# Closing expert groups: five output totals held open in PSUM, the sixth added through the gate bank

A Trainium2 kernel in raw Bass, reviewed for correctness before it was run.

## The reference

~~~python
import jax, jax.numpy as jnp
from jax import lax
import numpy as np
D_MODEL = 1024
BATCH = 1
SEQ = 128
DEPTH = 1
DEC_BATCH = 1
DEC_SEQ = 256
PAST_LEN = 128
GRID_W = 64
POOL_WIDTH = 512
POOL_GROUPS = 4
POOL_GROUP_DIM = POOL_WIDTH // POOL_GROUPS
POOL_WINDOWS = (2, 4, 8, 16)
MLSTM_HEADS = 4
MLSTM_HEAD_DIM = 128
MLSTM_WIDTH = MLSTM_HEADS * MLSTM_HEAD_DIM
MIX_WIDTH = POOL_WIDTH + MLSTM_WIDTH
N_DIR = 2
GATE_COLS = N_DIR * 2 * MLSTM_HEADS
IN_COLS = POOL_WIDTH + 4 * MLSTM_WIDTH + GATE_COLS
CHUNK = 64
N_EXPERTS = 64
TOP_K = 6
N_EXPERT_GROUPS = 8
TOPK_GROUPS = 4
EXPERT_DIM = 256
SHARED_DIM = 256
ROUTED_SCALE = 2.5
N_MOD = 6
EPS = 1e-6
kernel_name = "hybrid_pool_mlstm_moe_flow_step"
def rmsnorm(x, g):
    xf = x.astype(jnp.float32)
    y = xf * lax.rsqrt(jnp.mean(xf * xf, axis=-1, keepdims=True) + EPS)
    return y * g.astype(jnp.float32)
def box_mean(x, w, axis):
    n = x.shape[axis]
    xf = x.astype(jnp.float32)
    pad = [(0, 0)] * x.ndim
    pad[axis] = (1, 0)
    cs = jnp.pad(jnp.cumsum(xf, axis=axis), pad)
    idx = jnp.arange(n)
    lo = jnp.clip(idx - w // 2, 0, n)
    hi = jnp.clip(idx + w - w // 2, 0, n)
    s = jnp.take(cs, hi, axis=axis) - jnp.take(cs, lo, axis=axis)
    shape = [1] * x.ndim
    shape[axis] = n
    cnt = (hi - lo).astype(jnp.float32).reshape(shape)
    return s / cnt
def pool_mixer(u, w_pool, pool_scale, grid):
    B, T, _ = u.shape
    ug = u.astype(jnp.float32).reshape(B, T, POOL_GROUPS, POOL_GROUP_DIM)
    diffs = []
    for g, w in enumerate(POOL_WINDOWS):
        xg = ug[:, :, g, :]
        if grid:
            rows = T // GRID_W
            x2 = xg.reshape(B, rows, GRID_W, POOL_GROUP_DIM)
            mean = box_mean(box_mean(x2, w, 1), w, 2).reshape(B, T, POOL_GROUP_DIM)
        else:
            mean = box_mean(xg, w, 1)
        diffs.append(mean - xg)
    d = jnp.stack(diffs, axis=2)
    y = jnp.einsum("btgc,gce->btge", d, w_pool).reshape(B, T, POOL_WIDTH)
    return y * pool_scale
def mlstm_scan(q, k, v, log_i, log_f, C0, n0, m0):
    B, H, T, Dh = q.shape
    nc = T // CHUNK
    def chunks(a):
        return jnp.moveaxis(a.reshape(a.shape[:2] + (nc, CHUNK) + a.shape[3:]), 2, 0)
    causal = jnp.tril(jnp.ones((CHUNK, CHUNK), dtype=bool))
    def step(carry, xs):
        C, n, m = carry
        qc, kc, vc, ai, lf = xs
        b = jnp.cumsum(lf, axis=-1)
        d_intra = jnp.where(causal, b[..., :, None] - b[..., None, :] + ai[..., None, :], -jnp.inf)
        m_inter = b + m[..., None]
        m_t = jnp.maximum(m_inter, jnp.max(d_intra, axis=-1))
        w_inter = jnp.exp(m_inter - m_t)
        p = jnp.exp(d_intra - m_t[..., None]) * jnp.einsum("bhtd,bhsd->bhts", qc, kc)
        num = w_inter[..., None] * jnp.einsum("bhtd,bhde->bhte", qc, C) + jnp.einsum("bhts,bhse->bhte", p, vc)
        den = w_inter * jnp.einsum("bhtd,bhd->bht", qc, n) + jnp.sum(p, axis=-1)
        h = num / jnp.maximum(jnp.abs(den), jnp.exp(-m_t))[..., None]
        b_last = b[..., -1]
        g = b_last[..., None] - b + ai
        m_new = jnp.maximum(b_last + m, jnp.max(g, axis=-1))
        w_c = jnp.exp(b_last + m - m_new)
        kw = jnp.exp(g - m_new[..., None])[..., None] * kc
        C_new = w_c[..., None, None] * C + jnp.einsum("bhsd,bhse->bhde", kw, vc)
        n_new = w_c[..., None] * n + jnp.sum(kw, axis=2)
        return (C_new, n_new, m_new), h
    carry0 = (C0.astype(jnp.float32), n0.astype(jnp.float32), m0.astype(jnp.float32))
    (C, n, m), h = lax.scan(step, carry0, (chunks(q), chunks(k), chunks(v), chunks(log_i), chunks(log_f)))
    h = jnp.moveaxis(h, 0, 2).reshape(B, H, T, Dh)
    return h, C, n, m
def mlstm_mixer(q, k, v, o, gate_pre, b_gate, C0, n0, m0):
    B, T, _ = q.shape
    def heads(a):
        return a.astype(jnp.float32).reshape(B, T, MLSTM_HEADS, MLSTM_HEAD_DIM).transpose(0, 2, 1, 3)
    qh = heads(q)
    kh = heads(k) * (MLSTM_HEAD_DIM ** -0.5)
    vh = heads(v)
    pre = gate_pre.astype(jnp.float32).reshape(B, T, N_DIR, 2, MLSTM_HEADS) + b_gate.astype(jnp.float32)
    pre = pre.transpose(0, 2, 3, 4, 1)
    log_i = pre[:, :, 0]
    log_f = jax.nn.log_sigmoid(pre[:, :, 1])
    h_f, Cf, nf, mf = mlstm_scan(qh, kh, vh, log_i[:, 0], log_f[:, 0], C0[:, 0], n0[:, 0], m0[:, 0])
    rev = lambda a: jnp.flip(a, axis=2)
    h_b, Cb, nb, mb = mlstm_scan(rev(qh), rev(kh), rev(vh), rev(log_i[:, 1]), rev(log_f[:, 1]),
                                 C0[:, 1], n0[:, 1], m0[:, 1])
    h = (h_f + rev(h_b)).transpose(0, 2, 1, 3).reshape(B, T, MLSTM_WIDTH)
    y = jax.nn.sigmoid(o.astype(jnp.float32)) * h
    return y, jnp.stack([Cf, Cb], axis=1), jnp.stack([nf, nb], axis=1), jnp.stack([mf, mb], axis=1)
def moe(h, w_router, b_router, w_expert_gu, w_expert_down, w_shared_gu, w_shared_down):
    T = h.shape[0]
    s = jax.nn.sigmoid(jnp.einsum("td,de->te", h, w_router.astype(jnp.float32)))
    biased = s + b_router.astype(jnp.float32)
    grouped = biased.reshape(T, N_EXPERT_GROUPS, N_EXPERTS // N_EXPERT_GROUPS)
    gscore = jnp.sum(lax.top_k(grouped, 2)[0], axis=-1)
    _, gidx = lax.top_k(gscore, TOPK_GROUPS)
    gmask = jnp.sum(jax.nn.one_hot(gidx, N_EXPERT_GROUPS, dtype=jnp.float32), axis=1)
    emask = jnp.repeat(gmask, N_EXPERTS // N_EXPERT_GROUPS, axis=1)
    masked = jnp.where(emask > 0, biased, -jnp.inf)
    _, eidx = lax.top_k(masked, TOP_K)
    sel = jnp.take_along_axis(s, eidx, axis=-1)
    wts = sel / jnp.sum(sel, axis=-1, keepdims=True) * ROUTED_SCALE
    combine = jnp.sum(jax.nn.one_hot(eidx, N_EXPERTS, dtype=jnp.float32) * wts[..., None], axis=1)
    gu = jnp.einsum("td,edf->tef", h, w_expert_gu)
    act = jax.nn.silu(gu[..., :EXPERT_DIM]) * gu[..., EXPERT_DIM:] * combine[..., None]
    routed = jnp.einsum("tef,efd->td", act, w_expert_down)
    gs = h @ w_shared_gu
    shared = (jax.nn.silu(gs[..., :SHARED_DIM]) * gs[..., SHARED_DIM:]) @ w_shared_down
    return routed + shared
def layer(x, mod, grid, C0, n0, m0, g_pre_mix, w_in, b_gate, w_pool, pool_scale, w_out, g_post_mix,
          g_pre_ffn, w_router, b_router, w_expert_gu, w_expert_down, w_shared_gu, w_shared_down, g_post_ffn):
    B, T, D = x.shape
    shift_a, scale_a, gate_a, shift_f, scale_f, gate_f = [mod[:, i][:, None, :] for i in range(N_MOD)]
    h = rmsnorm(x, g_pre_mix) * (1.0 + scale_a) + shift_a
    z = h @ w_in
    u = z[..., :POOL_WIDTH]
    o0 = POOL_WIDTH
    q = z[..., o0:o0 + MLSTM_WIDTH]
    k = z[..., o0 + MLSTM_WIDTH:o0 + 2 * MLSTM_WIDTH]
    v = z[..., o0 + 2 * MLSTM_WIDTH:o0 + 3 * MLSTM_WIDTH]
    o = z[..., o0 + 3 * MLSTM_WIDTH:o0 + 4 * MLSTM_WIDTH]
    gate_pre = z[..., o0 + 4 * MLSTM_WIDTH:]
    y_pool = pool_mixer(u, w_pool, pool_scale, grid)
    y_ml, C, n, m = mlstm_mixer(q, k, v, o, gate_pre, b_gate, C0, n0, m0)
    mix = jnp.concatenate([y_pool, y_ml], axis=-1) @ w_out
    x = x + gate_a * rmsnorm(mix, g_post_mix)
    h = rmsnorm(x, g_pre_ffn) * (1.0 + scale_f) + shift_f
    f = moe(h.reshape(B * T, D), w_router, b_router, w_expert_gu, w_expert_down,
            w_shared_gu, w_shared_down).reshape(B, T, D)
    x = x + gate_f * rmsnorm(f, g_post_ffn)
    return x, C, n, m
def setup_inputs(seed: int = 0) -> dict:
    key = jax.random.key(seed)
    ks = jax.random.split(key, 26)
    D = D_MODEL
    H, Dh = MLSTM_HEADS, MLSTM_HEAD_DIM
    def nrm(k, shape, s):
        return jax.random.normal(k, shape, jnp.float32) * s
    def gain(k):
        return 1.0 + nrm(k, (DEPTH, D), 0.05)
    b_i = nrm(ks[0], (DEPTH, N_DIR, 1, H), 0.1)
    b_f = 3.0 + 3.0 * jax.random.uniform(ks[1], (DEPTH, N_DIR, 1, H), jnp.float32)
    return {
        "x_prompt": nrm(ks[2], (BATCH, SEQ, D), 1.0),
        "x_sample": nrm(ks[3], (DEC_BATCH, DEC_SEQ, D), 1.0),
        "state_C": nrm(ks[4], (DEC_BATCH, DEPTH, N_DIR, H, Dh, Dh), 0.3),
        "state_n": nrm(ks[5], (DEC_BATCH, DEPTH, N_DIR, H, Dh), 0.3),
        "state_m": nrm(ks[6], (DEC_BATCH, DEPTH, N_DIR, H), 1.0),
        "c": nrm(ks[7], (DEC_BATCH, D), 1.0),
        "c_ctx": nrm(ks[8], (D,), 1.0),
        "w_ada": nrm(ks[9], (DEPTH, D, N_MOD * D), 0.5 * D ** -0.5),
        "b_ada": nrm(ks[10], (DEPTH, N_MOD * D), 0.1),
        "g_pre_mix": gain(ks[11]),
        "w_in": nrm(ks[12], (DEPTH, D, IN_COLS), D ** -0.5),
        "b_gate": jnp.concatenate([b_i, b_f], axis=2),
        "w_pool": nrm(ks[13], (DEPTH, POOL_GROUPS, POOL_GROUP_DIM, POOL_GROUP_DIM), POOL_GROUP_DIM ** -0.5),
        "pool_scale": 1.0 + nrm(ks[14], (DEPTH, POOL_WIDTH), 0.1),
        "w_out": nrm(ks[15], (DEPTH, MIX_WIDTH, D), MIX_WIDTH ** -0.5),
        "g_post_mix": gain(ks[16]),
        "g_pre_ffn": gain(ks[17]),
        "w_router": nrm(ks[18], (DEPTH, D, N_EXPERTS), D ** -0.5),
        "b_router": nrm(ks[19], (DEPTH, N_EXPERTS), 0.01),
        "w_expert_gu": nrm(ks[20], (DEPTH, N_EXPERTS, D, 2 * EXPERT_DIM), D ** -0.5),
        "w_expert_down": nrm(ks[21], (DEPTH, N_EXPERTS, EXPERT_DIM, D), EXPERT_DIM ** -0.5),
        "w_shared_gu": nrm(ks[22], (DEPTH, D, 2 * SHARED_DIM), D ** -0.5),
        "w_shared_down": nrm(ks[23], (DEPTH, SHARED_DIM, D), SHARED_DIM ** -0.5),
        "g_post_ffn": gain(ks[24]),
    }
def reference(x_prompt, x_sample, state_C, state_n, state_m, c, c_ctx, w_ada, b_ada, g_pre_mix, w_in,
              b_gate, w_pool, pool_scale, w_out, g_post_mix, g_pre_ffn, w_router, b_router, w_expert_gu,
              w_expert_down, w_shared_gu, w_shared_down, g_post_ffn):
    B_ctx = x_prompt.shape[0]
    B_lat = x_sample.shape[0]
    xp = x_prompt.astype(jnp.float32)
    xs = x_sample.astype(jnp.float32)
    zC = jnp.zeros((B_ctx, N_DIR, MLSTM_HEADS, MLSTM_HEAD_DIM, MLSTM_HEAD_DIM), jnp.float32)
    zn = jnp.zeros((B_ctx, N_DIR, MLSTM_HEADS, MLSTM_HEAD_DIM), jnp.float32)
    zm = jnp.zeros((B_ctx, N_DIR, MLSTM_HEADS), jnp.float32)
    new_C, new_n, new_m = [], [], []
    for l in range(DEPTH):
        wts = (g_pre_mix[l], w_in[l], b_gate[l], w_pool[l], pool_scale[l], w_out[l], g_post_mix[l],
               g_pre_ffn[l], w_router[l], b_router[l], w_expert_gu[l], w_expert_down[l],
               w_shared_gu[l], w_shared_down[l], g_post_ffn[l])
        mod_ctx = (jax.nn.silu(c_ctx.astype(jnp.float32)) @ w_ada[l] + b_ada[l]).reshape(1, N_MOD, D_MODEL)
        mod_lat = (jax.nn.silu(c.astype(jnp.float32)) @ w_ada[l] + b_ada[l]).reshape(B_lat, N_MOD, D_MODEL)
        xp, Cc, nc_, mc = layer(xp, mod_ctx, False, zC, zn, zm, *wts)
        new_C.append(Cc)
        new_n.append(nc_)
        new_m.append(mc)
        xs, _, _, _ = layer(xs, mod_lat, True, state_C[:, l], state_n[:, l], state_m[:, l], *wts)
    new_state_C = jnp.stack(new_C, axis=1)
    new_state_n = jnp.stack(new_n, axis=1)
    new_state_m = jnp.stack(new_m, axis=1)
    return (xp, xs, new_state_C, new_state_n, new_state_m)
_drawn_inputs = setup_inputs
def setup_inputs(seed=0):
    import zlib
    import numpy as np
    out = dict(_drawn_inputs(seed))
    spreads = {}
    factors = {'g_post_ffn': 4.048}
    for name, (base, spread) in spreads.items():
        noise = np.random.default_rng([zlib.crc32(name.encode()), seed]).standard_normal(out[name].shape)
        drawn = base * np.exp(spread * noise) if base else spread * noise
        out[name] = __import__('jax').numpy.asarray(drawn.astype(out[name].dtype))
    for name, factor in factors.items():
        out[name] = (out[name] * factor).astype(out[name].dtype)
    return out
~~~

## The kernel before

This version passed the check below.

Parts that the change does not touch are left out, as marked.

~~~python
from contextlib import ExitStack
import numpy as np
import concourse.bass as bass
from concourse import mybir
P = 128
D = 1024
NC = D // P
T_CTX, T_LAT = 128, 256
T = T_CTX + T_LAT
NT = T // P
GRID_W = 64
WINDOWS = (2, 4, 8, 16)
H = 4
DH = 128
DV = DH + 1
MW = H * DH
NE = 64
NG = 8
TOPK = 6
TOPG = 4
F = 256
CAP = 64
EPS = 1e-6
ROUTED_SCALE = 2.5
NEG = -1e30
BIG = 1e30
FAR = 4096.0
BLOCK = 32
SLOTS = 5
PSLOTS = 4
RING = 8
BATCH = 4
FIXED = 6
TRIPLES = 3
SINGLES = 23
FIRST_SINGLE = NE - SINGLES
ROUNDS = -(-(T - BLOCK) // CAP)
N_OVER = (T * TOPK) // (BLOCK + 1) + 1
N_OVER += -N_OVER % 4
N_TAB = NE + N_OVER + 2
OVER_PAIRS = N_OVER // 2
LIFT = float(1 << 20)
# ... lines 43 to 73 left out
PLAN = plan()
GROUPS = len(PLAN)
LOADS = [r for g in PLAN for r, _, _ in g]
BATCHES = [[0, 1, 2]] + [list(range(k, min(k + BATCH, GROUPS))) for k in range(3, GROUPS, BATCH)]
NB = len(BATCHES)
BATCH_OF = [(b, j) for b, groups in enumerate(BATCHES) for j in range(len(groups))]
ENDS = [groups[-1] + 1 for groups in BATCHES]
# ... lines 81 to 84 left out
ALU = mybir.AluOpType
ACT = mybir.ActivationFunctionType
AX = mybir.AxisListType
C_IDENT = 0
C_TRI = C_IDENT + P
C_ONES = C_TRI + P
C_MASK = C_ONES + P
C_IOTA = C_MASK + 2 * P
C_RANK = C_IOTA + P
C_INDEX = C_RANK + 1
C_ROUND = C_INDEX + 1
C_KEY = C_ROUND + ROUNDS
C_END = C_KEY + NE
# ... lines 98 to 135 left out
def build_layer(nc, t_in, t_out):
    with ExitStack() as ctx:
# ... lines 138 to 150 left out
        def sem(name):
            return ctx.enter_context(nc.semaphore(name))
# ... lines 153 to 195 left out
        BC = region(24576)
        Z = region(49152)
# ... lines 198 to 264 left out
        R = BC
# ... lines 266 to 291 left out
        psum = ctx.enter_context(nc.psum_tensor("psum", [P, 8 * 512], F32))
# ... lines 293 to 348 left out
        mod_dram = nc.dram_tensor("mod_rows", [2, 12, 512], F32).ap()
        first_half_done, gated_ready = sem("first_half_done"), sem("gated_ready")
        CLOSING = [(0, 1), (5, 6), (2, 3)]
        TOTAL_BANK = [0, 1, 4, 5, 6, 7]
        x_dram = nc.dram_tensor("x_mid", [P, NT, D], F32).ap()
        def rows_to_dram(engine, m, first, end, semaphore):
            engine.dma_start(mod_dram[m, first:end, :].rearrange("i (j x) -> j i x", j=4), modrow[m:m + 97:32, first:end, :])\
                .then_inc(semaphore, 16)
        def row_from_dram(engine, dst, m, first, semaphore):
            engine.dma_start(dst, mod_dram[m:m + 1, first:first + 2, :].rearrange("m i x -> m (i x)").broadcast_to([P, D]))\
                .then_inc(semaphore, 16)
# ... lines 360 to 366 left out
        COL = {"u": 0, "q": MW, "k": 2 * MW, "v": 3 * MW, "o": 4 * MW}
        order = ["a0", "a2", "q", "a1", "a3", "a4", "a5", "k", "v", "a6", "a7", "o", "u", "a8", "a9",
                 "w0", "w1", "a10", "a11", "s"]
        chunk = {name: i for i, name in enumerate(order)}
        PRE = len(order) // PSLOTS
        assert len(order) % PSLOTS == 0 and chunk["s"] % PSLOTS == PSLOTS - 1
# ... lines 373 to 389 left out
        z_units = ([("q", i) for i in range(H)] + [("k", i) for i in range(H)] + [("v", i) for i in range(NT)]
                   + [("o", i) for i in range(NT)] + [("u", i) for i in range(NT)])
        by_act = [n for n, (w, _) in enumerate(z_units) if w in "qkou"]
        by_dve = [n for n, (w, _) in enumerate(z_units) if w == "v"]
        ends = {n: w for n, (w, _) in enumerate(z_units) if n + 1 == len(z_units) or z_units[n + 1][0] != w}
        def wait_chunk(engine, name):
            engine.wait_ge(gu_used[chunk[name] % PSLOTS], chunk[name] // PSLOTS + 1)
# ... lines 397 to 401 left out
        def z_bank(n):
            w, i = z_units[n]
            return (1, 2, 0, 7)[i] if w == "q" else 2 + i
        def before(n):
            same = [m for m in range(n) if z_bank(m) == z_bank(n)]
            return same[-1] if same else None
        SPLIT = [(w, half) for w in ("q", "k", "v", "o", "u", "w0", "w1") for half in range(2)]
        PARTS = ((0, 2), (2, 4), (4, 6), (6, 8))
        ON_ACT = (3, 7)
# ... lines 411 to 424 left out
        LAST_HALF = SPLIT.index(("w1", 1))
        LAST_CUT = 6
# ... lines 427 to 435 left out
        SH_BANK = [0, 2, 4]
        STEPS = 9
# ... lines 438 to 445 left out
        def products(t, n):
            h, d = divmod(n, 2)
            row = H * d + h
            if n >= 1:
                t.wait_ge(c_ready, n)
            for i in range(1, NT):
                ins = t.matmul(bank(7, DV * (i - 1), DV * i), qT[:, h, P * i:P * i + P], c0n[:, row, :],
                               start=True, stop=True)
            t.wait_ge(kw_ready, n + 1)
            t.matmul(bank(7, 2 * DV, 3 * DV), kw[n % 2][:, :], v1[:, 0, h, :], start=True, stop=True).then_inc(state_done, 1)
            t.wait_ge(p_ready, n + 1)
            if n >= 1:
                t.wait_ge(pv_read, 2 * n)
            pt = p_t[n % 2]
            bl = blocks(d)
            for qs in range(NT):
                mine = [b for b in range(4) if bl[b][1] == qs]
                for b in mine:
                    ins = t.matmul(bank(6, DV * qs, DV * (qs + 1)), pt[:, b, :], v1[:, bl[b][0], h, :],
                                   start=(b == mine[0]), stop=(b == mine[-1]))
            ins.then_inc(pv_done, 1)
        def load_wait(n):
            return n % SLOTS, 1 + n // SLOTS
        first_load = [sum(len(g) for g in PLAN[:k]) for k in range(GROUPS + 1)]
        HALF = (slice(0, NC // 2), slice(NC // 2, NC))
        HALVED_FIRST, HALVED_LAST = 2 * SLOTS, NE - len(PLAN[-1]) - len(PLAN[-2])
        def halved(n):
            return n < HALVED_FIRST or n >= HALVED_LAST
        def firsts(s, loads):
            return sum(halved(s + SLOTS * m) for m in range(loads))
        def gu_half(s, h):
            return gu_first[s] if h is HALF[0] else gu_in[s]
        def refills(k):
            return [n + SLOTS for n in range(first_load[k], first_load[k + 1]) if n + SLOTS < NE]
        OVER_STEP = BATCHES[NB - 2][0]
        LAST = BATCHES[NB - 1][0]
        ADDED = [(LAST - 1, c) for c in (2, 3, 4, 5)] + [(LAST, c) for c in (2, 3, 5)] + [(LAST + 1, 5)]
        ADD_BANK = [5, 6, 5, 6, 4, 5, 4, 7]
        FIRST_ADDED = 6 * LAST
        FIRST_DONE = FIRST_ADDED - 1
        GATE, Y, GATE_CLOSING, Y_CLOSING = 2, 3, 7, 2
        assert all(len(groups) == BATCH for groups in BATCHES[1:])
        def chunks_of(k):
            b, j = BATCH_OF[k]
            if b == NB - 1 or (b == 0 and j == 0):
                return []
            return [(b + 1, c) for c in (range(4 * j - 4, 4 * j) if b == 0 else (2 * j, 2 * j + 1))]
        unit = [{(c, j): NC * j + c for c in range(NC) for j in range(3)},
                {(c, j): BATCH * c + j for c in range(NC) for j in range(BATCH)}]
        for b in range(1, NB - 1):
            unit.append({(2 * j + u, g): unit[b][4 * u + g, j] for j in range(BATCH) for u in range(2)
                         for g in range(len(BATCHES[b + 1]))})
        bits = hgT[:, :, :].rearrange("p (a b c d e) q -> p a b c d e q", a=2, b=2, c=2, d=2, e=2)
        def columns_of(b, c):
            first = unit[b][c, 0]
            steps = [unit[b][c, g] - first for g in (1, 2)]
            assert all(unit[b][c, g] == first + sum(d for n, d in enumerate(steps) if g >> n & 1)
                       for g in range(len(BATCHES[b])))
            if len(BATCHES[b]) == 3:
                return hgT[:, :, :].rearrange("p (g c) q -> p c g q", c=NC)[:, c, 0:3, :], False
            at_bit = [slice(None) if 1 << (4 - n) in steps else first >> (4 - n) & 1 for n in range(5)]
            return bits[:, at_bit[0], at_bit[1], at_bit[2], at_bit[3], at_bit[4], :], steps == sorted(steps)
        def found_after(k):
            b, j = BATCH_OF[k]
            return b + 1 if j == 1 and b + 1 < NB else None
        block = ctx.enter_context(nc.Block())
        @block.sync
        def _(sp):
            for i in range(NT):
                src = t_in["x_prompt"][0] if i == 0 else t_in["x_sample"][0, P * (i - 1):P * i, :]
                sp.dma_start(x[:, i, :], src).then_inc(x_in, 16)
            def constants_of_mixer():
                sp.dma_start(poolm[:, :, :].rearrange("p g n -> p (g n)"), t_in["pool_constants"]).then_inc(pool_in, 16)
                sp.dma_start(w_pool[:, :, :], t_in["w_pool"][0].rearrange("g c e -> c g e")).then_inc(pool_in, 16)
# ... lines 520 to 526 left out
            issued = ["a0", "a2", "q", "a1", "a3", "q", "a4", "k", "v", "a5", "a6", "o", "a7"] + order[chunk["u"]:]
            for turn, name in enumerate(issued):
                i = chunk[name]
                s = i % PSLOTS
# ... lines 531 to 558 left out
            for k in range(GROUPS):
# ... lines 560 to 563 left out
                assert all((n >= first_load[GROUPS - 1]) == ending for n in chosen_e)
                for half, h in enumerate(HALF):
                    for n, e in chosen_e.items():
                        s = n % SLOTS
# ... lines 568 to 640 left out
            for i in range(NT - 1):
                sp.wait_ge(y_out, i + 1)
                dst = t_out[0][0] if i == 0 else t_out[1][0, P * (i - 1):P * i, :]
                sp.dma_start(dst, x[:, i, :]).then_inc(out_sem, 16)
            for n in range(2):
                cols = slice(512 * n, 512 * (n + 1))
# ... lines 647 to 651 left out
        def _(a):
# ... lines 653 to 680 left out
            def high_tokens(first, end):
                here = [c for c in range(end) if c in ON_ACT]
                a.wait_ge(h1_dve, 2 * (end - len(here)))
                if here:
                    a.wait_ge(h1_act, 2 * len(here))
                a.activation(tT_hi[first // 4][:, first % 4:end - 4 * (first // 4), :], hT[:, first:end, :], ACT.Copy)\
                    .then_inc(th_ready, 1)
# ... lines 688 to 846 left out
            a.activation(s_prob[:, :, :], bank(6, 0, NT * NE).rearrange("p (i e) -> p i e", i=NT), ACT.Sigmoid)\
                .then_inc(prob_ready, 1)
            def actT_evac(count, dst, source=7):
                a.wait_ge(aT_done, count)
                a.activation(dst[:, :, :], bank(source, 0, F).rearrange("p (j s) -> p j s", j=2), ACT.Copy)\
                    .then_inc(actT_ready, 1)
            for i in range(NT):
                if i:
                    sh_silu(i)
                actT_evac(i + 1, actT_s)
            def hgT_evac(b, c):
# ... lines 858 to 864 left out
                a.wait_ge(hgT_done, NC * b + c + 1)
                a.activation(dst, src, ACT.Copy).then_inc(hgT_ready, 1)
            def gate(p, s_last, loads, source=GATE):
                a.wait_ge(gu_used[s_last], loads * 2 + pre(s_last))
                a.wait_ge(a_ready, p + NT)
                a.activation(sil[:, :], bank(source, 0, F), ACT.Silu).then_inc(silu_ready, 1)
            def y_high(s_last, loads, source=Y):
                a.wait_ge(dn_used[s_last], loads + dn_base(s_last))
                a.activation(y_hi[:, :], bank(source, 0, 1024), ACT.Copy).then_inc(yhi_ready, 1)
            def y_high_halves(s_last, loads, source=Y):
                a.wait_ge(first_half_done, 1)
                a.activation(y_hi[:, 0:512], bank(source), ACT.Copy).then_inc(yhi_ready, 1)
                a.wait_ge(dn_used[s_last], loads + dn_base(s_last))
                a.activation(y_hi[:, 512:1024], bank(source + 1), ACT.Copy).then_inc(yhi_ready, 1)
            for c in range(NC):
                hgT_evac(0, c)
# ... lines 881 to 946 left out
        def _(v):
# ... lines 948 to 990 left out
            def shifted(c):
                if c + 1 in ON_ACT:
                    v.wait_ge(h1_act, 2 * ON_ACT.index(c + 1) + 2)
                for m, (lo, hi) in enumerate(((0, T_CTX), (T_CTX, T))):
                    v.tensor_scalar(hT[:, c, lo:hi], psum[:, T * c + lo:T * c + hi], modT[:, 1, c, m:m + 1],
# ... lines 996 to 1060 left out
            SEG = ((0, T_CTX), (T_CTX, T))
# ... lines 1062 to 1262 left out
            def f_first(i):
                for n in range(2):
                    if (i, n) != (NT - 1, 1):
                        v.wait_ge(f_done, 2 * i + n + 1)
                    else:
                        v.wait_ge(dn_used[PSLOTS - 1], 1)
                    v.tensor_copy(f_acc[:, i, 512 * n:512 * (n + 1)], bank(5 + n)).then_inc(f_added, 1)
            sh_a(1)
            v.wait_ge(grow2_in, 32)
# ... lines 1272 to 1339 left out
            HALVES = [(0, CAP), (CAP, P)]
# ... lines 1341 to 1355 left out
            own.link(v.tensor_scalar(alloc[:, :], ranks_of, float(FIRST_SINGLE), -float(BLOCK), ALU.is_ge, ALU.mult))
            own.link(v.tensor_scalar(part[:, :], ranks_of, float(FIXED + TRIPLES), float(BLOCK), ALU.is_lt, ALU.mult))
            own.link(v.tensor_tensor(alloc[:, :], alloc[:, :], part[:, :], ALU.add))
            own.link(v.tensor_scalar(part[:, :], ranks_of, float(FIXED), -float(BLOCK), ALU.is_lt, ALU.mult))
            own.link(v.scalar_tensor_tensor(alloc[:, :], alloc[:, :], float(CAP), part[:, :], ALU.add, ALU.add))
            own.link(v.tensor_tensor(part[:, :], counts, alloc[:, :], ALU.subtract))
            for g in range(3):
                tokens_of(3, g, g, parts_of(g))
# ... lines 1364 to 1366 left out
            def over_items():
                for r in range(ROUNDS):
                    own.add(v.tensor_scalar(flags[:, r, :], part[:, :], float(CAP * r), None, ALU.is_gt))
                own.wait()
                fl = flags[:, :, :].rearrange("p r e -> p (r e)")
                ix = index[:, :, :].rearrange("p r e -> p (r e)")
                own.link(v.tensor_tensor_scan(ix, fl, fl, 0.0, ALU.add, ALU.bypass))
                mt = match[:, :, :].rearrange("p r e -> p (r e)")
# ... lines 1375 to 1385 left out
            def group_act(p, ring, source=GATE):
                v.wait_ge(silu_ready, p + (NT + 1))
                v.wait_ge(aT_done, p + NT)
                v.wait_ge(wsl_ready, p + 1)
                v.scalar_tensor_tensor(act[:, :, :].rearrange("s j q -> s q j"), sil[:, :].rearrange("s (q j) -> s q j", j=2),
                                       wsl[:, ring:ring + 1], bank(source, F, 2 * F).rearrange("s (q j) -> s q j", j=2),
                                       ALU.mult, ALU.mult).then_inc(a_ready, 1)
            def low_y(p, source=Y):
                v.wait_ge(yhi_ready, p + 1)
                v.tensor_tensor(y_lo[:, :], bank(source, 0, 1024), y_hi[:, :].bitcast(F32), ALU.subtract).then_inc(y_ready, 1)
            def low_y_halves(source):
                for n in range(2):
                    cols = slice(512 * n, 512 * (n + 1))
                    v.wait_ge(yhi_ready, GROUPS + n)
                    v.tensor_tensor(y_lo[:, cols], bank(source + n), y_hi[:, cols].bitcast(F32), ALU.subtract).then_inc(y_ready, 1)
            def f_add(p):
                for c in range(6):
                    i, n = divmod(c, 2)
                    v.wait_ge(f_done, p * 6 + (5 + c + 1))
                    v.wait_ge(f_added, p * 6 + (c + 1))
                    dst = f_acc[:, i, 512 * n:512 * (n + 1)]
                    v.tensor_tensor(dst, dst, bank(5 + n), ALU.add).then_inc(f_added, 1)
            def over_table():
                v.wait_ge(tab_done, 1)
# ... lines 1410 to 1412 left out
            def over_count():
                own.link(v.tensor_scalar(match[0:1, 0, 0:OVER_PAIRS], const[0:1, C_IOTA:C_IOTA + OVER_PAIRS], 2.0,
                                         index[0:1, ROUNDS - 1, NE - 1:NE], ALU.mult, ALU.is_lt))
                own.link(v.tensor_reduce(items[0:1, 2:3], match[0:1, 0, 0:OVER_PAIRS], AX.X, ALU.add))
                by_parity = match[0:1, 0, 0:OVER_PAIRS].rearrange("p (n two) -> p two n", two=2)
                own.link(v.tensor_reduce(items[0:1, 3:5], by_parity, AX.X, ALU.add))
                own.link(v.tensor_tensor(items[0:1, 3:4], items[0:1, 3:4], items[0:1, 4:5], ALU.subtract))
                own.link(v.tensor_copy(table_e[0:1, N_TAB + 1:N_TAB + 2], items[0:1, 3:4]))
                v.tensor_copy(table_e[0:1, N_TAB:N_TAB + 1], items[0:1, 2:3]).then_inc(tab_ready, 1)
                v.wait_ge(tab_ready, 1)
            def group(k):
                b, j = BATCH_OF[k]
                nxt = found_after(k - 1) if k else None
                if nxt is not None:
                    for m, g in enumerate(BATCHES[nxt]):
                        tokens_of(ENDS[nxt], m, g % RING, parts_of(g))
                if k == OVER_STEP + 2:
                    over_table()
                group_act(k, k % RING)
                if k:
                    f_add(k - 1)
                onehot_T(k % 2, k % RING)
                if k == 0:
                    make_onehot(1, 1)
                    f_first(2)
                    make_onehot(1, 2)
                    make_onehot(1, 3)
                elif b == 0:
                    make_onehot(2, 2 * j - 2)
                    make_onehot(2, 2 * j - 1)
                elif b + 2 < NB and j < len(BATCHES[b + 2]):
                    make_onehot(b + 2, j)
                if k < GROUPS - 1:
                    low_y(k)
                if k == OVER_STEP:
                    over_items()
                if k == OVER_STEP + 2:
                    over_count()
            def f_add_closing(p):
                for n, (q, c) in enumerate(ADDED):
                    if q == p:
                        v.wait_ge(f_done, FIRST_DONE + n + 1)
                        v.wait_ge(f_added, FIRST_ADDED + n)
                        dst = f_acc[:, c // 2, 512 * (c % 2):512 * (c % 2 + 1)]
                        v.tensor_tensor(dst, dst, bank(ADD_BANK[n]), ALU.add).then_inc(f_added, 1)
            def group_closing(k):
                group_act(k, k % RING, GATE_CLOSING)
                f_add_closing(k - 1)
                onehot_T(k % 2, k % RING)
                if k < GROUPS - 1:
                    low_y(k, Y_CLOSING)
            for k in range(LAST):
                group(k)
            def over(jj, q):
                p = jj * 2 + (GROUPS + q)
                own.count = jj * (2 * STEPS) + (count0 + q * STEPS)
                make_onehot_over(jj, q)
                tokens_of(p + 1, 0, q, HALVES)
                f_add(jj * 2 + (GROUPS + q - 1))
                onehot_T((GROUPS + q) % 2, q)
                group_act(p, q)
                low_y(p + 1)
            def gated(i, source):
                v.wait_ge(total_done, i + 1)
                v.tensor_tensor(last_t[i][:, :], bank(source, 0, 1024),
                                gate_rows[min(i, 1)][:, :], ALU.mult).then_inc(gated_ready, 1)
            def result(i):
                v.wait_ge(fsq, i + 1)
                v.wait_ge(gated_ready, i + 1)
                own.link(v.reciprocal(rstd[:, i:i + 1], sum_sq[:, i:i + 1]))
                for cols in [slice(0, D)] if i < NT - 1 else [slice(0, 512), slice(512, D)]:
                    v.scalar_tensor_tensor(x[:, i, cols], last_t[i][:, cols], rstd[:, i:i + 1], x[:, i, cols],
                                           ALU.mult, ALU.add).then_inc(y_out, 1)
            def closing(sources):
                v.wait_ge(gate_rows_in, 32)
                v.wait_ge(x_back, 16 * NT)
                gated(0, sources[0])
                gated(1, sources[1])
                gated(2, sources[2])
                result(0)
                result(1)
# ... lines 1494 to 1496 left out
            with v.If(n_pairs < 1):
                for k in range(LAST, GROUPS):
                    group_closing(k)
                low_y_halves(Y_CLOSING)
                closing(TOTAL_BANK[0::2])
            with v.Else():
                own.count = branch_count
                for k in range(LAST, GROUPS):
                    group(k)
                count0 = own.count
# ... lines 1507 to 1521 left out
        def _(g):
            g.wait_ge(zeroed, 2)
            ada_rows = t_in["b_ada"][0].rearrange("(i j x) -> j i x", i=12, j=4)
            for m in range(2):
                g.dma_start(modrow[m:m + 97:32, :, :], ada_rows).then_inc(rows_in, 16)
                for n, name in enumerate(("g_pre_mix", "g_post_mix", "g_pre_ffn")):
                    g.dma_start(grow[m:m + 97:32, n, :, :], t_in[name][0].rearrange("(i j x) -> j i x", i=2, j=4))\
                        .then_inc(rows_in, 16)
# ... lines 1530 to 1545 left out
            for m in range(2):
                for k, first in enumerate((4, 8, 6)):
                    row_from_dram(g, bc[:, 3 * m + k, :], m, first, bc_in[m])
            low(g, 12)
# ... lines 1550 to 1563 left out
        def _(t):
# ... lines 1565 to 1610 left out
            def z_chunk(w):
                units = [n for n, (name, _) in enumerate(z_units) if name == w]
                s = chunk[w] % PSLOTS
                for half in range(2):
                    t.wait_ge(w_lo_ready, SPLIT.index((w, half)) + 1)
                    if w == "q":
                        t.wait_ge(tl_ready, 2 * half + 1)
                    for n in units:
# ... lines 1619 to 1624 left out
                        if half == 0 and prior is not None:
                            if prior in by_act:
                                t.wait_ge(z_act, by_act.index(prior) + 1)
                            else:
                                t.wait_ge(z_dve, by_dve.index(prior) + 1)
                        for j in range(4):
                            c = 4 * half + j
# ... lines 1632 to 1732 left out
            def wo_step(n, half, i):
# ... lines 1734 to 1743 left out
                elif half == 1 and n == 1:
                    ins.then_inc(wo_done, 1)
            t.wait_ge(w_lo_ready, SPLIT.index(("w0", 0)) + 1)
            t.wait_ge(tl_ready, len(PARTS) + 1)
            t.wait_ge(p_ready, 2 * H)
# ... lines 1749 to 1763 left out
            mixed_T(2)
            t.wait_ge(w_lo_ready, SPLIT.index(("w0", 1)) + 1)
            for i in range(NT):
                t.wait_ge(mT_ready, i + 1)
                wo_step(0, 1, i)
            t.wait_ge(w_lo_ready, SPLIT.index(("w1", 0)) + 1)
            wo_step(1, 0, 0)
            wo_step(1, 0, 1)
# ... lines 1772 to 1799 left out
            EVERY = [(i, part) for i in range(NT) for part in (h_hi, h_lo)]
# ... lines 1801 to 1810 left out
            def sh_down(i):
                t.wait_ge(actT_ready, i + 1)
                t.wait_ge(dn_in[s_sh], 16)
                for n in range(2):
                    if i:
                        t.wait_ge(f_added, 2 * (i - 1) + n + 1)
                    for j in range(2):
                        ins = t.matmul(bank(5 + n), actT_s[:, j, :], w_dn[s_sh][:, j, 512 * n:512 * (n + 1)],
                                       start=(j == 0), stop=(j == 1))
                    ins.then_inc(f_done if (i, n) != (NT - 1, 1) else dn_used[s_sh], 1)
            t.wait_ge(mT_ready, NT)
            ada(10)
# ... lines 1823 to 1870 left out
            def combine(p, c, par):
                i, n = divmod(c, 2)
                t.wait_ge(f_added, p * 6 + (c + 5))
                for part in (y_hi, y_lo):
                    ins = t.matmul(bank(5 + n), onehotT[par][:, i, :], part[:, 512 * n:512 * (n + 1)],
                                   start=(part is y_hi), stop=(part is y_lo))
                ins.then_inc(f_done, 1)
            def tiles_of(group_slots, width):
                made = []
# ... lines 1880 to 1906 left out
            def down(p, tiles, uses, target=Y):
                t.wait_ge(actT_ready, p + (NT + 1))
                for s, loads in uses:
                    t.wait_ge(dn_in[s], (loads + dn_base(s)) * 16)
# ... lines 1911 to 1913 left out
            def down_last(p, tiles, uses, target, between):
                t.wait_ge(actT_ready, p + (NT + 1))
                t.wait_ge(dn_first, 16 * len(uses))
                for n in range(2):
# ... lines 1918 to 1945 left out
            def group(k):
# ... lines 1947 to 1959 left out
                        next(outputs, None)
                def piece(n):
                    if n < len(pieces):
                        gather(*pieces[n])
                some_outputs(2)
                piece(0)
                if k == 0:
                    sh_down(2)
                transposes(k + (NT + 1), act)
                piece(1)
                some_outputs(2)
                piece(2)
                some_outputs(1)
                piece(3)
                some_outputs(1)
                if k < GROUPS - 1:
                    down(k, tiles, uses)
                else:
                    down_last(k, tiles, uses, Y, lambda: None)
                if k == OVER_STEP + 1:
                    over_rows()
                if found_after(k) is not None:
                    batch_slots(found_after(k))
            def total_begun(c, added):
                t.wait_ge(f_added, FIRST_ADDED + added)
                t.matmul(bank(TOTAL_BANK[c]), ident, f_acc[:, c // 2, 512 * (c % 2):512 * (c % 2 + 1)],
                         start=True, stop=False)
            def total_part(c, par, part, last=False):
                return t.matmul(bank(TOTAL_BANK[c]), onehotT[par][:, c // 2, :],
                                part[:, 512 * (c % 2):512 * (c % 2 + 1)], start=False, stop=last)
            def total_more(c, par):
                for part in (y_hi, y_lo):
                    total_part(c, par, part)
            def outputs_ready(k):
                t.wait_ge(y_ready, k)
                t.wait_ge(ohT_ready, k)
            def added_output(n):
                p, c = ADDED[n]
                here = [m for m in range(n) if ADD_BANK[m] == ADD_BANK[n]]
                t.wait_ge(f_added, FIRST_ADDED + (here[-1] + 1 if here else ADD_BANK[n] - 6))
                for part in (y_hi, y_lo):
                    ins = t.matmul(bank(ADD_BANK[n]), onehotT[p % 2][:, c // 2, :],
                                   part[:, 512 * (c % 2):512 * (c % 2 + 1)], start=(part is y_hi), stop=(part is y_lo))
                ins.then_inc(f_done, 1)
            def closing_groups():
                def gates_of(k, cs=range(NC)):
                    group_gate_up(k, cs, GATE_CLOSING)
                def down_of(k):
                    uses, tiles = weights_of(k)
                    down(k, tiles, uses, Y_CLOSING)
                k = LAST
                before = (k - 1) % 2
                gates_of(k)
                total_begun(0, 0)
                total_begun(1, 0)
                outputs_ready(k)
                total_more(0, before)
                transposes(k + (NT + 1), act, GATE_CLOSING)
                total_more(1, before)
                for n in range(4):
                    added_output(n)
                down_of(k)
                k = LAST + 1
                before = (k - 1) % 2
                gates_of(k)
                outputs_ready(k)
                total_more(0, before)
                total_more(1, before)
                added_output(4)
                transposes(k + (NT + 1), act, GATE_CLOSING)
                added_output(5)
                total_begun(4, 4)
                total_more(4, before)
                added_output(6)
                down_of(k)
                k = LAST + 2
                before = (k - 1) % 2
                gates_of(k)
                outputs_ready(k)
                total_more(0, before)
                total_more(1, before)
                total_more(4, before)
                transposes(k + (NT + 1), act, GATE_CLOSING)
                total_begun(2, 7)
                total_begun(3, 7)
                total_more(2, before)
                total_more(3, before)
                t.wait_ge(actT_ready, k + (NT + 1))
                added_output(7)
                down_of(k)
                k = LAST + 3
                before = (k - 1) % 2
                t.wait_ge(f_added, FIRST_ADDED + 8)
                gates_of(k, range(0, NC // 2))
                outputs_ready(k)
                for c in (0, 1, 2):
                    total_more(c, before)
                gates_of(k, range(NC // 2, NC))
                for c in (3, 4):
                    total_more(c, before)
                transposes(k + (NT + 1), act, Y_CLOSING)
                total_begun(5, 8)
                total_more(5, before)
                uses, tiles = weights_of(k)
                down_last(k, tiles, uses, Y_CLOSING, lambda: None)
                t.wait_ge(ohT_ready, GROUPS)
                for n in range(2):
                    t.wait_ge(yhi_ready, GROUPS + n)
                    for i in range(NT):
                        total_part(2 * i + n, k % 2, y_hi)
                    t.wait_ge(y_ready, GROUPS + n)
                    for i in range(NT):
                        ins = total_part(2 * i + n, k % 2, y_lo, True)
                        if n:
                            ins.then_inc(total_done, 1)
            assert len(BATCHES[NB - 1]) == BATCH
            for k in range(LAST):
                group(k)
            def over(jj, q):
                p = jj * 2 + (GROUPS + q)
                loads = jj + (loads_of(0) + 1)
                uses = [(2 * q, loads), (2 * q + 1, loads)]
                tiles = tiles_of([(2 * q, 0, CAP), (2 * q + 1, CAP, P)], CAP)
                t.wait_ge(oh_ready, p + (NB + 1 - GROUPS))
                slots(onehot_over, token_w[:, 0, 0, :, :], 0, 2)
                t.wait_ge(hgT_ready, p * 2 + (NC * NB - 2 * GROUPS))
                for c in range(NC):
                    for i in range(NT):
                        for part in (h_hi, h_lo):
                            ins = t.matmul(bank(c // 4, P * (c % 4), P * (c % 4) + P), part[:, i, c, :], onehot_over[:, i, :],
                                           start=(i == 0 and part is h_hi), stop=(i == NT - 1 and part is h_lo))
                    if c % 4 == 3:
                        ins.then_inc(hgT_done, 1)
                t.wait_ge(y_ready, p + 1)
                t.wait_ge(ohT_ready, p)
                for c in range(6):
                    combine(jj * 2 + (GROUPS + q - 1), c, (GROUPS + q - 1) % 2)
                t.wait_ge(hgT_ready, p * 2 + (NC * NB - 2 * GROUPS + 2))
                gate_up(tiles, lambda c: hgT_over[:, c, :], uses, (0, 0))
                transposes(p + (NT + 1), act)
                down(p, tiles, uses)
            def total_so_far(c):
                i, n = divmod(c, 2)
                t.matmul(bank(CLOSING[i][n]), ident, f_acc[:, i, 512 * n:512 * (n + 1)], start=True, stop=False)
            def last_outputs(par, i):
                for n in range(2):
                    t.matmul(bank(CLOSING[i][n]), onehotT[par][:, i, :], y_hi[:, 512 * n:512 * (n + 1)], start=False, stop=False)
                    ins = t.matmul(bank(CLOSING[i][n]), onehotT[par][:, i, :], y_lo[:, 512 * n:512 * (n + 1)],
                                   start=False, stop=True)
                ins.then_inc(total_done, 1)
# ... lines 2110 to 2124 left out
            with t.Else():
                for k in range(LAST, GROUPS):
                    group(k)
                odd = t.value_load(table_e[0:1, N_TAB + 1:N_TAB + 2], min_val=0, max_val=1)
# ... lines 2129 to 2137 left out
                with t.Else():
                    t.nop()
                t.wait_ge(f_added, n_pairs * 6 + 6 * GROUPS)
                first_totals()
                t.wait_ge(ohT_ready, n_pairs + GROUPS)
# ... lines 2143 to 2147 left out
_INS = ["x_prompt", "x_sample", "state_C", "state_n", "state_m", "c", "c_ctx", "w_ada", "b_ada", "g_pre_mix", "w_in",
        "b_gate", "w_pool", "pool_scale", "w_out", "g_post_mix", "g_pre_ffn", "w_router", "b_router", "w_expert_gu",
        "w_expert_down", "w_shared_gu", "w_shared_down", "g_post_ffn"]
_OUTS = [(1, T_CTX, D), (1, T_LAT, D), (1, 1, 2, H, DH, DH), (1, 1, 2, H, DH), (1, 1, 2, H)]
def kernel(**inputs):
# ... lines 2153 to 2160 left out
    for key, a in arrays.items():
        t_in[key[3:]] = nc.dram_tensor(key, a.shape, mybir.dt.from_np(a.dtype), kind="ExternalInput").ap()
    t_out = [nc.dram_tensor(f"out_{i}", shape, F32, kind="ExternalOutput").ap() for i, shape in enumerate(_OUTS)]
# ... lines 2164 to 2167 left out
~~~

## The change

When no overflow pairs exist, the last four expert groups end the routed sum in PSUM. The change opens five of the six output totals at the first closing group and accumulates every later group's output straight into them, which drops most of the additions into `f_acc`. The sixth total shares bank 7 with the gate product, so its three intermediate outputs go through that bank once the activation transposes have been evacuated, and VectorE adds them to `f_acc`. One loop replaces three hand-ordered groups.

~~~diff
--- before.py
+++ after.py
@@ -478,10 +478,9 @@
         def refills(k):
             return [n + SLOTS for n in range(first_load[k], first_load[k + 1]) if n + SLOTS < NE]
         OVER_STEP = BATCHES[NB - 2][0]
         LAST = BATCHES[NB - 1][0]
-        ADDED = [(LAST - 1, c) for c in (2, 3, 4, 5)] + [(LAST, c) for c in (2, 3, 5)] + [(LAST + 1, 5)]
-        ADD_BANK = [5, 6, 5, 6, 4, 5, 4, 7]
+        ADDED = [LAST - 1, LAST, LAST + 1]
         FIRST_ADDED = 6 * LAST
         FIRST_DONE = FIRST_ADDED - 1
         GATE, Y, GATE_CLOSING, Y_CLOSING = 2, 3, 7, 2
         assert all(len(groups) == BATCH for groups in BATCHES[1:])
@@ -1448,14 +1447,14 @@
                     over_items()
                 if k == OVER_STEP + 2:
                     over_count()
             def f_add_closing(p):
-                for n, (q, c) in enumerate(ADDED):
-                    if q == p:
-                        v.wait_ge(f_done, FIRST_DONE + n + 1)
-                        v.wait_ge(f_added, FIRST_ADDED + n)
-                        dst = f_acc[:, c // 2, 512 * (c % 2):512 * (c % 2 + 1)]
-                        v.tensor_tensor(dst, dst, bank(ADD_BANK[n]), ALU.add).then_inc(f_added, 1)
+                if p in ADDED:
+                    n = ADDED.index(p)
+                    v.wait_ge(f_done, FIRST_DONE + n + 1)
+                    v.wait_ge(f_added, FIRST_ADDED + n)
+                    dst = f_acc[:, NT - 1, 512:1024]
+                    v.tensor_tensor(dst, dst, bank(GATE_CLOSING), ALU.add).then_inc(f_added, 1)
             def group_closing(k):
                 group_act(k, k % RING, GATE_CLOSING)
                 f_add_closing(k - 1)
                 onehot_T(k % 2, k % RING)
@@ -1992,74 +1991,46 @@
                     total_part(c, par, part)
             def outputs_ready(k):
                 t.wait_ge(y_ready, k)
                 t.wait_ge(ohT_ready, k)
-            def added_output(n):
-                p, c = ADDED[n]
-                here = [m for m in range(n) if ADD_BANK[m] == ADD_BANK[n]]
-                t.wait_ge(f_added, FIRST_ADDED + (here[-1] + 1 if here else ADD_BANK[n] - 6))
+            def added_output(p):
+                t.wait_ge(actT_ready, p + 1 + (NT + 1))
                 for part in (y_hi, y_lo):
-                    ins = t.matmul(bank(ADD_BANK[n]), onehotT[p % 2][:, c // 2, :],
-                                   part[:, 512 * (c % 2):512 * (c % 2 + 1)], start=(part is y_hi), stop=(part is y_lo))
+                    ins = t.matmul(bank(GATE_CLOSING), onehotT[p % 2][:, NT - 1, :], part[:, 512:1024],
+                                   start=(part is y_hi), stop=(part is y_lo))
                 ins.then_inc(f_done, 1)
             def closing_groups():
                 def gates_of(k, cs=range(NC)):
                     group_gate_up(k, cs, GATE_CLOSING)
-                def down_of(k):
+                for k in range(LAST, GROUPS - 1):
+                    before = (k - 1) % 2
+                    if k > LAST:
+                        t.wait_ge(f_added, FIRST_ADDED + k - LAST)
+                    gates_of(k)
+                    if k == LAST:
+                        for c in range(5):
+                            total_begun(c, 0)
+                    outputs_ready(k)
+                    for c in range(3):
+                        total_more(c, before)
+                    transposes(k + (NT + 1), act, GATE_CLOSING)
+                    for c in range(3, 5):
+                        total_more(c, before)
+                    added_output(k - 1)
                     uses, tiles = weights_of(k)
                     down(k, tiles, uses, Y_CLOSING)
-                k = LAST
+                k = GROUPS - 1
                 before = (k - 1) % 2
-                gates_of(k)
-                total_begun(0, 0)
-                total_begun(1, 0)
-                outputs_ready(k)
-                total_more(0, before)
-                transposes(k + (NT + 1), act, GATE_CLOSING)
-                total_more(1, before)
-                for n in range(4):
-                    added_output(n)
-                down_of(k)
-                k = LAST + 1
-                before = (k - 1) % 2
-                gates_of(k)
-                outputs_ready(k)
-                total_more(0, before)
-                total_more(1, before)
-                added_output(4)
-                transposes(k + (NT + 1), act, GATE_CLOSING)
-                added_output(5)
-                total_begun(4, 4)
-                total_more(4, before)
-                added_output(6)
-                down_of(k)
-                k = LAST + 2
-                before = (k - 1) % 2
-                gates_of(k)
-                outputs_ready(k)
-                total_more(0, before)
-                total_more(1, before)
-                total_more(4, before)
-                transposes(k + (NT + 1), act, GATE_CLOSING)
-                total_begun(2, 7)
-                total_begun(3, 7)
-                total_more(2, before)
-                total_more(3, before)
-                t.wait_ge(actT_ready, k + (NT + 1))
-                added_output(7)
-                down_of(k)
-                k = LAST + 3
-                before = (k - 1) % 2
-                t.wait_ge(f_added, FIRST_ADDED + 8)
+                t.wait_ge(f_added, FIRST_ADDED + len(ADDED))
                 gates_of(k, range(0, NC // 2))
                 outputs_ready(k)
                 for c in (0, 1, 2):
                     total_more(c, before)
                 gates_of(k, range(NC // 2, NC))
                 for c in (3, 4):
                     total_more(c, before)
                 transposes(k + (NT + 1), act, Y_CLOSING)
-                total_begun(5, 8)
+                total_begun(5, len(ADDED))
                 total_more(5, before)
                 uses, tiles = weights_of(k)
                 down_last(k, tiles, uses, Y_CLOSING, lambda: None)
                 t.wait_ge(ohT_ready, GROUPS)
~~~

## The check

The check is the build for the chip, then a run in the instruction-level simulator with its race detector on. The run must end, and the outputs must be finite and agree with the reference within bounds. The ways it can end:

A. it passes
B. a data race: two accesses to the same memory (SBUF, PSUM or DRAM) that nothing orders, a PSUM bank conflict among them
C. a semaphore race: a wait that different increments can meet, or an increment or clear that is not ordered with a wait and can change what the wait sees
D. deadlock or hang: instructions wait on each other for ever, whether the build finds the cycle, the simulator stops, or the run times out
E. NaN or inf turns up in an output or on the way
F. wrong values: finite, but they differ from the reference by more than the check allows
G. a read of memory that was never written or still holds another tile's data, or an access out of bounds
H. the build refuses the kernel: no space, an operand or instruction that the hardware rules do not allow, or a check of the builder such as low-precision accumulation
I. the chip stops the program with an error

## The review, before the run

**Semaphore counts.**
- `f_done` receives 5 increments from `sh_down` and 6 for each of the outputs 0 to LAST-2. That is 6·LAST-1 = `FIRST_DONE`.
- `f_added` receives 6 from `f_first` and 6·(LAST-1) from `f_add`. That is 6·LAST = `FIRST_ADDED`.
- Closing adds three increments to each. `added_output(k - 1)` in trip k meets `v.wait_ge(f_done, FIRST_DONE + n + 1)` with n = k-LAST. The counts match.

**Bank 7.**
- The gate product is read by ScalarE and by `group_act`, and the transposes follow that read through `a_ready`.
- `added_output(p)` waits `actT_ready >= p + 1 + (NT + 1)`, which is group k's own evacuation.
- VectorE then reads the bank. The next trip waits `f_added >= FIRST_ADDED + k - LAST` before its gates, and the last group waits for +3. Safe.

**Deadlock.** In trip k, `group_act(k)` precedes the `f_done` wait. PE reaches `added_output` after `a_ready` and `actT_ready`, and needs the resulting `f_added` only in trip k+1. No cycle.

**`y_hi`, `y_lo` and `onehotT`.**
- All reads of group k-1's parts precede `down(k)` (`down_last` in the last group), and both writers follow `dn_used`, except that in the last group the first halves follow `first_half_done`.
- `onehot_T(k % 2)` follows the `f_done` wait for the first three closing groups.
- For the last group it follows `silu_ready`, which depends on later PE work. Safe.

**Arithmetic.**
- Totals 0 to 4 start from `f_acc` through LAST-2. They add LAST-1 to LAST+1 in the loop, LAST+2 in the tail and LAST+3 at the end.
- Total 5 takes the first three through `f_acc`. Each output is counted once.
- `TOTAL_BANK[0::2]` = 0, 4, 6 matches the pairs read in `closing`.

**Opening the totals, bank by bank, at k == LAST.** `total_begun(c, 0)` for c = 0 to 4 writes banks 0, 1, 4, 5 and 6. It runs after `gates_of(LAST)` and before `outputs_ready(LAST)`. Its only wait is `f_added >= FIRST_ADDED`.
- Banks 0 and 1 were already opened here in the old version.
- Banks 5 and 6 were last read by `f_add(LAST - 2)`, which this wait covers.
- Bank 4 is different. The ordinary group LAST-1 runs `down(k, tiles, uses)` with `Y = 3`, and y is 1024 columns wide, so it fills banks 3 and 4. ScalarE reads both in `y_high`. VectorE reads both in `low_y(LAST - 1)` through `bank(source, 0, 1024)`.

In VectorE's `group(LAST - 1)`, `f_add(k - 1)` comes before `low_y(k)`. The value 6·LAST is therefore reached before `low_y(LAST - 1)` starts, and it says nothing about that read. The proof that the read is over is `t.wait_ge(y_ready, k)` in `outputs_ready(LAST)`, which PE executes only after all five totals have been opened.

The old version first wrote bank 4 in `added_output(4)`, after `outputs_ready(LAST + 1)`, and opened total 2 there in group LAST+2. The change moved that write ahead of its protection.

Could `gates_of(LAST)` supply the order? Its natural inputs are gathered activations and weight loads. Neither needs `low_y(LAST - 1)`. The table count was published at `OVER_STEP + 2` = LAST-2, which is also too early. The gate matmuls take time and may usually hide the overlap, but time is not an ordering edge.

If the overlap happens, `start=True` overwrites the second half of y. By the Trainium skill's "PSUM — Partial Sum Buffer", a TensorE write beside another engine's read in the same bank and quadrant is also a collision.

**Remaining doubt.** `group_gate_up` is not shown and could hold a `y_ready` wait, although a separate `outputs_ready` suggests it does not. The path also runs only when `n_pairs < 1`, which looks like the intended common case.

**Least trusted place.** `for c in range(5): total_begun(c, 0)` at c = 2.

Chances: A 17%, B 74%, C 2%, D 2%, E 1%, F 2%, G 1%, H 1%, I 0%.
Forecast: B

## The result

The version failed with a data race.

~~~text
PsumBankConflict: PSUM bank conflict (core 0): PE WRITE(psum) and the earlier DVE READ(psum) both use PSUM bank 4, partitions 0-31, and nothing orders them: the earlier instruction is DVE instruction #964 and engine PE is only synchronized with DVE instructions through #962. Two engines may not access one 2048-byte PSUM bank within the same 32-partition quadrant at the same time, reads included and whether or not their bytes overlap (here partitions 0-127 on DVE and 0-127 on PE): the bank is one single-ported RAM per partition and the hardware does not arbitrate. On trn2 the NEFF runs to completion and NRT reports TRAINIUM_NC_ERROR_TYPE_PSUM_COLLISION (NRT_EXEC_COMPLETED_WITH_ERR, code 1004), a colliding read can return corrupted data and a colliding Activation or DVE write is mostly dropped; measured for every pairing of a PE write, an Activation read or write and a DVE read or write in one block, clean across quadrants and across banks. Order the two with a semaphore wait, or put them on different banks. (neuron-cc's scheduler fences such pairs, in a pass concourse does not run; Tile serializes the accesses to each PSUM bank.)
Prior Instruction I-6171 : DVE TensorTensor wait:S[yhi_ready]>=23 out=[dt.float32r@y_lo_135_set:[[1024, 128], [1, 1024]]] in=[dt.float32@psum_set+1536:[[4096, 128], [1, 1024]], dt.float32@y_hi_134_set:[[1024, 128], [1, 1024]]] op=AluOpType.subtract  update:S[y_ready]++1
Current Instruction I-10288 :  PE Matmult wait:S[f_added]>=138 out=[dt.float32@psum_set+2048:[[4096, 128], [1, 512]]] in=[dt.float32@f_acc_168_set+1024:[[3072, 128], [1, 512]], dt.float32@const_77_set:[[840, 128], [1, 128]]] start_tensor_calc=True stop_tensor_calc=False tile_size=(128, 128) tile_position=(0, 0) 
~~~

## The repair

A later version passed the same check. Against the failing version:

~~~diff
--- before.py
+++ after.py
@@ -2000,22 +2000,22 @@
                 ins.then_inc(f_done, 1)
             def closing_groups():
                 def gates_of(k, cs=range(NC)):
                     group_gate_up(k, cs, GATE_CLOSING)
                 for k in range(LAST, GROUPS - 1):
                     before = (k - 1) % 2
                     if k > LAST:
                         t.wait_ge(f_added, FIRST_ADDED + k - LAST)
                     gates_of(k)
+                    outputs_ready(k)
                     if k == LAST:
                         for c in range(5):
                             total_begun(c, 0)
-                    outputs_ready(k)
                     for c in range(3):
                         total_more(c, before)
                     transposes(k + (NT + 1), act, GATE_CLOSING)
                     for c in range(3, 5):
                         total_more(c, before)
                     added_output(k - 1)
                     uses, tiles = weights_of(k)
                     down(k, tiles, uses, Y_CLOSING)
                 k = GROUPS - 1
~~~

## Which parts matter

Each of these was run through the same check:

- only the part of the repair at lines 2009 to 2009 (from `if k == LAST:`) of the failing version: passed the check
- only the part of the repair at lines 2012 to 2012 (from `outputs_ready(k)`) of the failing version: failed with a data race, as before

## Why

The fault is the line `total_begun(c, 0)` under `for c in range(5):`, at c = 2. It runs in the trip `k == LAST`, before `outputs_ready(k)`.

The tool's numbers place both instructions.
- The matmul waits `f_added >= 138`. `total_begun(c, 0)` waits `FIRST_ADDED + 0` = 6·LAST, so LAST = 23.
- Its input starts at `f_acc` + 1024, which is i = 1, n = 0, so c = 2. Its output starts at `psum` + 2048, which is bank 4 = `TOTAL_BANK[2]`.
- The VectorE subtraction waits `yhi_ready >= 23`. `low_y(p)` waits `p + 1`, so this is `low_y(22)`, the one in group LAST-1.
- That subtraction reads 1024 columns from `psum` + 1536. With `Y = 3` they cover banks 3 and 4.

VectorE's order in `group(22)` is `group_act`, `f_add(21)`, `onehot_T`, `low_y(22)`. The other conditional branches do not apply: `b + 2 < NB` is false, and 22 is `OVER_STEP + 3`.

The sixth addition of `f_add(21)` brings `f_added` to 138. PE may then pass its wait while `low_y(22)` has yet to read bank 4. The message says PE is synchronized through DVE #962 and the read is #964. This fits the last addition, then one instruction from `onehot_T` (whose body is left out), then the subtraction. `gates_of(23)` supplies no later edge, or the checker would have credited it.

The edge that covers the read is `t.wait_ge(y_ready, k)` in `outputs_ready(k)`. The first 23 increments of `y_ready` come from `low_y(0)` to `low_y(22)`. In the failing version PE executes that wait only after all five totals have been opened.

The earlier version had no such overlap. In group LAST it opened only totals 0 and 1, in banks 0 and 1. Its first write to bank 4 in the closing groups was `added_output(4)` in group LAST+1, after `outputs_ready`. The change moved the first bank-4 write to group LAST and ahead of its guard.

The repair moves `outputs_ready(k)` to before `if k == LAST:`. The part runs separate its two edits. Inserting the wait before the opening, with the old wait left in place, passed. Only removing the later wait failed with the same kind of race. The insertion is therefore the cure. The removal is tidying, because a second wait on values already reached orders nothing new.

This is a real cure. PE cannot open total 2 in bank 4 until `low_y(22)` has completed and raised `y_ready` to 23. The wait also covers ScalarE's `y_high` read of banks 3 and 4, because `low_y` itself waits on `yhi_ready`.

The inserted wait holds back all five openings in group LAST, though only bank 4 was reported. Delaying c = 2 alone should be enough (not run). Waiting on `y_ready` alone, without `ohT_ready`, should also order this pair (not run).

The evidence does not settle how often the two accesses would overlap in time, nor what the delay costs.

## On a chip

It could do harm on a chip: the Trainium skill's "PSUM — Partial Sum Buffer" says a TensorE write overlapping another engine's read in one bank and quadrant raises a collision error and mostly gives the reader wrong data. Even without an exact collision, `start=True` could overwrite the half of y in bank 4 before `low_y` had read it, as the code shows. Whether the gate matmuls of the first closing group usually hide the overlap is not shown.

## The review in hindsight

The review was right, and it named the exact place, c = 2 of `for c in range(5): total_begun(c, 0)`. The deciding step was to go through the five opened banks and ask of each why it was free to be written. It saw that y is 1024 columns wide, so `Y = 3` also occupies bank 4. It then compared the wait with the reader's place in VectorE's order: "`f_add(k - 1)` comes before `low_y(k)`", so 6·LAST says nothing about that read.

It also found the edge that would have ordered the pair, `t.wait_ge(y_ready, k)`, and saw that it came after the write. That is what the repair moved.

One remaining doubt was that the omitted `group_gate_up` might hold a `y_ready` wait. The message closes this: PE was synchronized with DVE only through #962. Its counts agree with the message, where 6·LAST is 138.

## What to carry to other kernels

When a change opens a PSUM accumulation earlier, list the last reader of each target bank on each engine again, and include operands wider than one bank, since a 1024-column fp32 tile starting at bank 3 also holds bank 4. For each such reader, check that the wait before the new write cannot be met until that read has completed, most plainly through an increment that the read itself carries. A semaphore raised by the same engine two instructions earlier does not cover it. A correct wait placed after the write gives no protection, and here inserting it before the write was enough to pass.
